# A change to a kernel

A Trainium2 kernel in raw Bass. Each change is traced through the code before it is run; then its result is given, and at the end why.

## The inputs

From the reference program:

~~~python
D_MODEL = 1024
BATCH = 1
SEQ = 256
DEPTH = 2
SSD_EXPAND = 2
SSD_D_INNER = SSD_EXPAND * D_MODEL
SSD_HEAD_DIM = 64
SSD_N_HEADS = SSD_D_INNER // SSD_HEAD_DIM
SSD_N_GROUPS = 4
SSD_HEADS_PER_GROUP = SSD_N_HEADS // SSD_N_GROUPS
SSD_D_STATE = 128
SSD_CONV_WIDTH = 4
SSD_CHUNK = 128
SSD_CONV_DIM = SSD_D_INNER + 2 * SSD_N_GROUPS * SSD_D_STATE
S5_WIDTH = D_MODEL
S5_GROUP = 16
S5_N_GROUPS = S5_WIDTH // S5_GROUP
S5_STATE = 64
S5_MIN_STEP = 0.001
S5_MAX_STEP = 0.1
S5_MAX_REAL = -1e-4
FFN_HIDDEN = 2816
RMS_EPS = 1e-6
IN_PROJ_DIM = SSD_D_INNER + SSD_CONV_DIM + SSD_N_HEADS + S5_WIDTH + 2 * D_MODEL
SPLITS = list(np.cumsum([SSD_D_INNER, SSD_CONV_DIM, SSD_N_HEADS, S5_WIDTH, D_MODEL]))
HEAD_DIM = 64
MIX_HEADS = 12
MIX_WIDTH = MIX_HEADS * HEAD_DIM
MEM_HEADS = 4
MEM_WIDTH = MEM_HEADS * HEAD_DIM
MEM_LEN = 256
CONV_WIDTH = 3
ROPE_DIM = HEAD_DIM // 4
ROPE_THETA = 500000.0
MOBA_BLOCK = 256
MOBA_TOPK = 3
MOBA_Q_CHUNK = 16
D_FF = 2816
N_EXPERTS = 8
def setup_inputs(seed=0):
    out = dict(first_inputs(seed))
    for name, value in second_inputs(seed + 1).items():
        if name != "x":
            out[name + "_2"] = value
    return out
def setup_inputs(seed=0):
    import zlib
    import numpy as np
    out = dict(_drawn_inputs(seed))
    spreads = {}
    factors = {'s5_lambda_re': 200.0,
     'ffn2_post_g': 2.894,
     's5_lambda_im': 22.128,
     's5_b_re': 32.28,
     's5_b_im': 29.122,
     's5_c_re': 30.408,
     's5_c_im': 27.168,
     's5_log_step': 24.528}
    for name, (base, spread) in spreads.items():
        noise = np.random.default_rng([zlib.crc32(name.encode()), seed]).standard_normal(out[name].shape)
        drawn = base * np.exp(spread * noise) if base else spread * noise
        out[name] = jnp.asarray(drawn.astype(out[name].dtype))
    for name, factor in factors.items():
        out[name] = (out[name] * factor).astype(out[name].dtype)
    return out
~~~

## The kernel

This version passes the check below. Parts that the changes do not touch are left out, as marked.

~~~python
from collections import defaultdict
from contextlib import ExitStack, contextmanager
import numpy as np
import concourse.bass as bass
from concourse import mybir
F32 = mybir.dt.float32
F32R = mybir.dt.float32r
BF16 = mybir.dt.bfloat16
I32 = mybir.dt.int32
ALU = mybir.AluOpType
ACT = mybir.ActivationFunctionType
AX_X = mybir.AxisListType.X
MULT, ADD, SUB, MIN, MAX, EQ = ALU.mult, ALU.add, ALU.subtract, ALU.min, ALU.max, ALU.is_equal
P = 128
T = 256
D = 1024
DT = D // P
DEPTH = 2
HID = 2816
STEPS = HID // 256
N_EXPERTS = 8
# ... lines 22 to 26 left out
RING = 3
# ... lines 28 to 30 left out
ALPHA = float((2 * DEPTH) ** 0.25)
# ... lines 32 to 49 left out
B_MEM, B_INA = 0, 4
# ... lines 51 to 59 left out
CONST = {}
def _layout():
    at = 0
    for name, n in (("ident", 128), ("ones", 128), ("tri", 384), ("before", 128), ("iota", 128),
                    ("blocks", 128), ("cmask", 2), ("swap", 128), ("freq", 1), ("first", 8)):
        CONST[name] = (at, n)
        at += n
    return at
CONST_COLS = _layout()
def constants():
    p = np.arange(P)
    c = np.zeros((P, CONST_COLS), np.float32)
    def put(name, a):
        at, n = CONST[name]
        c[:, at:at + n] = a
# ... lines 75 to 92 left out
    put("first", (N_EXPERTS - np.arange(N_EXPERTS))[None, :])
# ... lines 94 to 96 left out
PER = {
    "step": {
        "weights_ready": 3, "staged": 2, "chunk_used": 3, "gate_a": 1, "up_a": 1, "raw_a": 16, "raw_b": 16,
        "raw_c": 16, "hi_ready": 3, "silu_done": 2, "dve_step": 2},
    "expert": {
        "front_ready": 11, "back_ready": 11, "down_ready": 11, "x_ready": 2, "staged": 11, "hidden_ready": 11,
# ... lines 103 to 105 left out
        "down_in_1": 64, "down_in_2": 48, "hi_ready": 33, "xh_ready": 2, "moe_silu": 11, "kh_ready": 11,
        "dve_step": 1},
    "pass": {
        "front_ready": 88, "back_ready": 88, "down_ready": 88, "x_ready": 16, "staged": 88, "hidden_ready": 88,
# ... lines 110 to 112 left out
        "back_in_2": 768, "down_in_1": 512, "down_in_2": 384, "hi_ready": 264, "xh_ready": 16, "moe_silu": 88,
        "kh_ready": 88, "dve_step": 10},
    "layer": {
        "weights_ready": 123, "gains_in": 160, "prm_ready": 1, "scaled_ready": 6, "x_ready": 14, "staged": 76,
# ... lines 117 to 119 left out
        "group_sq": 4, "acc_read": 2, "chunk_used": 123, "prm_psum": 1, "turned": 12, "gate_a": 22, "up_a": 22,
# ... lines 121 to 126 left out
class Count:
# ... lines 128 to 138 left out
    def due(self, name, n=1):
        self.seen[name] += n
        return self._value(self.seen, name)
    def one(self, name):
        self.given[name] += 1
        return 1
# ... lines 145 to 151 left out
    def loop(self, eng, n, where):
        before = [dict(k) for k in (self.seen, self.given)]
        with eng.Fori(0, n) as i:
            self.loops.append((i, where))
            yield i
            self.loops.pop()
        for k, old in zip((self.seen, self.given), before):
            for name in list(k):
                delta = k[name] - old.get(name, 0)
                if delta:
                    assert PER[where].get(name) == delta, (where, name, delta)
                    if isinstance(n, int):
                        k[name] += delta * (n - 1)
        if not isinstance(n, int):
            self.loops.append((n - 1, where))
# ... lines 167 to 174 left out
def s5_at(k, first):
    t, odd = divmod(k - first, 2)
    return t if odd == 0 and 0 <= t < S5_TILES else None
def build(nc, a, out):
    ctx = ExitStack()
    with ctx:
# ... lines 181 to 183 left out
        w_hi = sb("w_hi", [P, RING, 2048], F32R)
        w_lo = sb("w_lo", [P, RING, 2048], F32R)
        H = sb("H", [P, 2, D])
        x_hi = sb("x_hi", [P, DT, T], F32R)
        x_lo = sb("x_lo", [P, DT, T], F32R)
# ... lines 189 to 193 left out
        U5 = sb("U5", [P, DT, T])
# ... lines 195 to 211 left out
        PS = ctx.enter_context(nc.psum_tensor("PS", [P, 8, 512], F32))
        ACC = PS[:, 0:4, :].rearrange("p b (u n) -> p (b u) n", u=2)
        ACC_FLAT = PS[:, 0:4, :].rearrange("p b n -> p (b n)")
        def cst(name, rows=P, lo=0, n=None):
            at, width = CONST[name]
            return con[0:rows, at + lo:at + (lo + n if n else width)]
        def wk(at, *shape):
            n = int(np.prod(shape))
            v = work[:, at:at + n]
            names = "abc"[:len(shape)]
            return v.rearrange(f"p ({' '.join(names)}) -> p {' '.join(names)}", **dict(zip(names, shape))) if len(shape) > 1 else v
        def flat(tiles):
            return tiles.rearrange("p k n -> p (k n)")
        squares = wk(0, DT, T)
        by_token = lambda tiles: flat(tiles).rearrange("p (t n) -> p t n", t=2)
# ... lines 227 to 229 left out
        merged = wk(2048, DT, T)
# ... lines 231 to 239 left out
        router = prm[:, 96:160].rearrange("p (k e) -> p k e", k=DT)
# ... lines 241 to 268 left out
        m1, m2 = (work[:, at:at + 512].rearrange("p (r q n) -> p r q n", r=2, q=4) for at in (6080, 6592))
        h5 = work[:, 7104:7104 + 8 * (CHUNKS + 1)].rearrange("p (q r n) -> p q r n", q=4, r=2)
        ins = flat(XC[:, 8:12, :]).rearrange("p (w n) -> p w n", w=8)
        tables = [flat(XC[:, at:at + 2, :]).rearrange("p (q r n) -> p q r n", q=4, r=2)
                  for at in (12, 16, 18, 20, 22, 16, 18, 12)]
# ... lines 274 to 290 left out
        names = ("raw_a raw_b raw_c hi_ready weights_ready chunk_used consts_in x_in params_in params_done "
                 "gains_in prm_psum prm_ready setup_done h_ready squared rooted xh_ready x_ready gain_in weighed scaled_ready turned logit_ready "
                 "gate_a up_a silu_done staged c_evicted tap_done silu_conv c_ready c_psum b_ready in_psum in_ready cv_ready "
# ... lines 294 to 303 left out
        LANDED = ("raw_a", "raw_b", "raw_c")
        MOE_SLOT = dict(zip(("front", "back", "down"), MOE_SLOTS))
        MOE_RAW = {"front": (raw[:, MOE_SLOT["front"], :], flat(XC[:, 8:16, :]), flat(XC[:, 0:8, :])),
                   "back": (raw[:, MOE_SLOT["back"], :], flat(XC[:, 16:24, :]), flat(G[:, 8:16, :])),
                   "down": (raw[:, MOE_SLOT["down"], :], flat(G[:, 0:8, :]), wk(0, 2048))}
        MOE_LANDED = {kind: (LANDED[slot], kind + "_in_1", kind + "_in_2") for kind, slot in MOE_SLOT.items()}
# ... lines 310 to 312 left out
        def chunk_r(w, row):
            return w[row:row + 256, :].rearrange("(k p) n -> p k n", p=P)
        @block.sync
        def _(sp):
            n = Count()
            def load(slot, src, cols=2048, alone=False):
                sp.wait_ge(s["weights_ready"], n.due("weights_ready"))
                if alone:
# ... lines 321 to 328 stand in the diff
                sp.dma_start(gain, row.to_broadcast([P, D])).then_inc(s["gain_in"], 16)
            def load_shift(row):
                sp.dma_start(shift, row.to_broadcast([P, D])).then_inc(s["gain_in"], 16)
            def ffn(gate, up, down, first=0):
                with n.loop(sp, STEPS - first, "step") as j:
                    ffn_step(gate, up, down, j * 256 + 256 * first)
            def load_block_2():
                sp.dma_start(x_tok, a["mem_2"][0].rearrange("(t p) d -> p t d", p=P)).then_inc(s["mem_in"], 16)
# ... lines 337 to 351 left out
            def load_params(l):
                for i, name in enumerate(("s5_lambda_re", "s5_lambda_im")):
# ... lines 354 to 363 left out
                for i, part in enumerate(("re", "im")):
                    sp.dma_start(b_raw[:, i, :, :], a["s5_b_" + part][l].rearrange("(q g) n c -> (g n) q c", g=2))\
                      .then_inc(s["params_in"], 16)
                    sp.dma_start(c_raw[:, i, :, :], a["s5_c_" + part][l].rearrange("(t g) c n -> (g c) t n", g=8))\
                      .then_inc(s["params_in"], 16)
            sp.dma_start(H[:, :, :], a["x"][0].rearrange("(t p) d -> p t d", p=P)).then_inc(s["x_in"], 16)
            sp.dma_start(con[:, :], a["consts"]).then_inc(s["consts_in"], 16)
# ... lines 371 to 377 stand in the diff
                    load_params(0)
                ffn(*ffn1, first=1)
                c = MIX
                z0, xbc0, dt0, u0, ga0 = 0, INNER, INNER + 3072, INNER + 3072 + 32, INNER + 3072 + 32 + D
                at = {"u": u0, "d": dt0, "x": xbc0, "g": ga0, "z": z0}
                for col in (at[kind] + 256 * i for kind, i in TICKS):
                    w = P if col == dt0 else 256
                    load(c % RING, chunk_c(a["w_in"][l], col, w), 8 * w, alone=(col == 0))
# ... lines 386 to 402 left out
                ffn_step(*ffn2, 0)
                sp.wait_ge(s["h_ready"], n.due("h_ready", 2))
                load_gain(a["ffn2_post_g"][l:l + 1, :])
                ffn_step(*ffn2, 256)
                if l < DEPTH - 1:
# ... lines 408 to 411 left out
                ffn(*ffn2, first=2)
# ... lines 413 to 431 left out
            ffn_step(*dense, 0)
# ... lines 433 to 435 left out
            ffn(*dense, first=1)
# ... lines 437 to 448 left out
            def load_half(kind, e, j, dst, landed):
                top = 512 if kind == "back" else 0
                for g in range(2):
                    col = HID * g + 256 * j
                    sp.dma_start(dst.rearrange("p (k g n) -> p k g n", k=4, g=2)[:, :, g, :],
                                 gu[e][top:top + 512, col:col + 256].rearrange("(k p) n -> p k n", p=P)).then_inc(s[landed], 16)
            def moe_load(kind, e, j):
# ... lines 456 to 461 left out
                if kind == "down":
# ... lines 463 to 467 left out
            def moe_loads(e, j, following=None):
                ahead, at = (e, j + 1) if j < STEPS - 1 else (following, 0)
                moe_load("front", ahead, at)
                moe_load("back", ahead, at)
                moe_load("down", e, j)
            for kind in ("front", "back"):
                sp.wait_ge(s["weights_ready"], n.due("weights_ready"))
                load_half(kind, 0, 0, MOE_RAW[kind][0], MOE_LANDED[kind][0])
            sp.wait_ge(s["weights_ready"], n.due("weights_ready"))
# ... lines 477 to 483 left out
            with n.loop(sp, passes, "pass"):
                moe_load("down", 0, 0)
# ... lines 486 to 488 left out
                with n.loop(sp, N_EXPERTS - 1, "expert") as e:
# ... lines 490 to 500 left out
        def _(pe):
            n = Count()
            mm = nc.tensor.matmul
            run = [0, 0]
            def warm(bank, count):
                for _ in range(count):
                    mm(PS[:, bank, 0:256], cst("ident"), con[:, 0:256], start=True, stop=True, skip_group_check=True)
            def product(dst, slot, hi, lo, w0, start):
# ... lines 509 to 518 stand in the diff
                if run[1] >= 2:
                    pe.wait_ge(s["c_evicted"], n.due("c_evicted"))
                bank = 4 + run[0] % 2
# ... lines 522 to 529 stand in the diff
                if waiting:
                    pe.wait_ge(s["c_evicted"], v)
                run[0] = run[1] = 0
            def r_tile(slot, kt, k):
                for o in range(DT):
                    last = product(ACC[:, o, :], slot, k_hi[:, k, :], k_lo[:, k, :], kt * D + o * P, False)
                return last
            def r_chunk(c, i):
                pe.wait_ge(s["weights_ready"], n.due("weights_ready"))
# ... lines 539 to 541 left out
                last.then_inc(s["chunk_used"], n.one("chunk_used"))
            def token_chunk(c, i, bank=0):
                slot = c % RING
                pe.wait_ge(s["weights_ready"], n.due("weights_ready"))
                for kt in range(2):
                    pe.wait_ge(s["staged"], n.due("staged"))
                    for t in range(2):
                        hi, lo = (x[:, (2 * i + kt) % 4, t * P:(t + 1) * P] for x in (k_hi, k_lo))
                        for left, right in ((hi, w_hi), (hi, w_lo), (lo, w_hi)):
                            for b in range(2):
                                last = mm(PS[:, bank + 2 * t + b, :], left, right[:, slot, kt * D + 512 * b:kt * D + 512 * (b + 1)],
                                          start=False, stop=True, skip_group_check=True)
                last.then_inc(s["chunk_used"], n.one("chunk_used"))
            def turn_stream(src, event):
                for t in range(2):
                    pe.wait_ge(s[event], n.due(event))
                    for k in range(DT):
                        last = nc.tensor.transpose(ACC[:, k, t * P:(t + 1) * P], src[:, t, k * P:(k + 1) * P], cst("ident"))
                        if t and k % 2:
                            last.then_inc(s["turned"], n.one("turned"))
            def zero_acc(bank=0):
                for b in range(bank, bank + 4):
                    mm(PS[:, b, :], zero_bf[0:1, :], zero_bf[0:1, 0:1].to_broadcast([1, 512]), start=True, stop=True,
                       skip_group_check=True)
            def sum_features(src, bank, tiles=DT):
                for k in range(tiles):
                    last = mm(PS[:, bank, 0:T], cst("ones"), src[:, k, :], start=(k == 0), stop=(k == tiles - 1))
                return last
            def turn_row(dst, src):
                return mm(dst, src, cst("ident", 32, 0, 32), start=True, stop=True, skip_group_check=True)
            def turn_s5_rows():
                pe.wait_ge(s["s5_ready"], n.due("s5_ready"))
                for j, row in enumerate((0, 1, 2, 3, 4, 5, 9)):
                    turn_row(PS[:, 7, 32 * j:32 * j + 32], s5row[:, row, :])
# ... lines 576 to 586 stand in the diff
                    if turned:
# ... lines 588 to 594 stand in the diff
                    turn_s5_rows()
                    step(turned=True)
                with n.loop(pe, STEPS - 2 - S5_ROWS_AT if rows else STEPS - 1, "step"):
                    step()
            def s5_turn(t):
                pe.wait_ge(s["c_ready"], n.due("c_ready"))
                if t:
                    pe.wait_ge(s["local_masked"], n.due("local_masked"))
# ... lines 603 to 613 left out
            def s5_in(t):
                cv = cvecs[t % 2]
                pe.wait_ge(s["cv_ready"], n.due("cv_ready"))
                for r in range(2):
                    for q in range(4):
                        last = mm(PS[32 * q:32 * q + 32, 6, 0:P], bvecs[:, 4 * r, 32 * q:32 * q + 32],
                                  cv[:, q, 5 * r:5 * r + 4, :].rearrange("p k n -> p (k n)"), start=(r == 0), stop=(r == 1),
                                  skip_group_check=True)
                last.then_inc(s["local_psum"], n.one("local_psum"))
                pe.wait_ge(s["in_ready"], n.due("in_ready"))
                for k in range(4):
                    for r in range(2):
                        for q in range(4):
                            o = 32 * q
                            last = mm(PS[:, q, r * CHUNKS:(r + 1) * CHUNKS], ins[o:o + 32, 4 * r + k, :],
                                      phases[o:o + 32, t, 3 - k, :], start=(k == 0 and r == 0), stop=(k == 3),
                                      skip_group_check=True)
                last.then_inc(s["e_psum"], n.one("e_psum"))
            def s5_out(t):
# ... lines 633 to 636 left out
                for d in range(4):
                    mm(PS[:, 7, d * CHUNKS:T], local[:, d, :], phases[:, t, 0:4 - d, :].rearrange("p j n -> p (j n)"),
                       start=(d == 0), stop=False, skip_group_check=True)
                for i in range(4):
                    for r in range(2):
                        for q in range(4):
                            last = mm(PS[32 * q:32 * q + 32, 7, i * CHUNKS:(i + 1) * CHUNKS], cv[:, q, 5 * r + i + 1, :],
                                      h5[:, q, r, 0:CHUNKS], start=False, stop=(r == 1), skip_group_check=True)
                last.then_inc(s["y5_psum"], n.one("y5_psum"))
            def ssd_prepare(i):
# ... lines 647 to 652 left out
                if i % 2 == 0:
                    if g:
                        pe.wait_ge(s["gm_ready"], n.due("gm_ready"))
                    mm(PS[:, 2, 0:T], XC[:, 16 + g, 0:P], XC[:, 20 + g, :], start=True, stop=True, skip_group_check=True)
                    mm(PS[:, 2, T:T + P], XC[:, 16 + g, P:T], XC[:, 20 + g, P:T], start=False, stop=True,
                       skip_group_check=True).then_inc(s["gm_psum"], n.one("gm_psum"))
                if i:
                    pe.wait_ge(s["decay_ready"], n.due("decay_ready", 4))
                for h in range(4):
                    last = mm(PS[:, h // 2, (h % 2) * T:(h % 2 + 1) * T],
                              cst("ident", 32, 4 * i + h, 1).to_broadcast([32, P]), dt_rows[:, 4, :],
                              start=(h % 2 == 0), stop=True, skip_group_check=True)
# ... lines 665 to 673 left out
            def ssd_output(i):
                if i == 7:
                    pe.wait_ge(s["xt_ready"], n.due("xt_ready"))
                for u in range(2):
                    if i >= 1:
                        pe.wait_ge(s["y_ready"], n.due("y_ready"))
                    for hh in range(2):
# ... lines 681 to 683 left out
                        mm(PS[o:o + 64, 6 + u, 0:T], w[:, u * P + o:u * P + o + 64], d[:, 0:T],
                           start=True, stop=True, skip_group_check=True)
                        last = mm(PS[o:o + 64, 6 + u, P:T], w[:, T + u * P + o:T + u * P + o + 64], d[:, T:T + P],
                                  start=False, stop=True, skip_group_check=True)
                    last.then_inc(s["y_psum"], n.one("y_psum"))
            def mixer():
                for k, (kind, i) in enumerate(TICKS):
                    c_chunk(MIX + k, *((1, P) if kind == "d" else ()), fresh=(k == 0))
                    for first, part in ((1, s5_turn), (4, s5_out), (2, s5_in)):
                        t = s5_at(k, first)
                        if t is not None:
                            part(t)
                    if MIX + k == C_Z - 1:
# ... lines 697 to 699 left out
                        for j, (row, lo) in enumerate(((3, 0), (3, P), (4, 0), (4, P), (1, 0))):
# ... lines 701 to 707 left out
                warm(0, 5)
                end_run()
                n.due("gm_ready")
                n.due("decay_ready", 4)
                for g in range(GROUPS):
                    if g == 2:
                        pe.wait_ge(s["y_ready"], n.due("y_ready", 2))
                    pe.wait_ge(s["group_sq"], n.due("group_sq"))
                    sum_features(group_squares[g % 2], 4 + g, 4).then_inc(s["group_sum"], n.one("group_sum"))
# ... lines 717 to 722 stand in the diff
                        pe.wait_ge(s["acc_read"], n.due("acc_read"))
                        zero_acc()
                    if kind == "b":
                        r_chunk(C_G + k, i)
                    else:
                        c_chunk(C_G + k)
                end_run(waiting=True)
                n.due("acc_read")
                warm(6, 10)
                zero_acc(4)
                for i in range(4):
                    token_chunk(C_OUT + i, i, 4)
            pe.sem_inc(s["chunk_used"], RING)
            n.given["chunk_used"] += RING
# ... lines 737 to 743 stand in the diff
                last.then_inc(s["prm_psum"], n.one("prm_psum"))
                pe.wait_ge(s["prm_ready"], n.due("prm_ready"))
                turn_stream(scaled, "scaled_ready")
                ffn(rows=True)
                warm(4, 16)
                turn_stream(scaled, "scaled_ready")
                mixer()
# ... lines 751 to 756 stand in the diff
                    whi, wlo = (x[:, slot, k * 256:(k + 1) * 256] for x in (w_hi, w_lo))
                    mm(dst, hi, whi, start=(k == 0), stop=False, skip_group_check=True)
                    mm(dst, lo, whi, start=False, stop=False, skip_group_check=True)
                    last = mm(dst, hi, wlo, start=False, stop=True, skip_group_check=True)
                return last
            def v_chunk(c):
                if run[1] >= 2:
                    pe.wait_ge(s["c_evicted"], n.due("c_evicted"))
                bank = 4 + run[0] % 2
                run[0] += 1
                run[1] += 1
                pe.wait_ge(s["weights_ready"], n.due("weights_ready"))
                for t in range(2):
                    last = row_tile(PS[:, bank, t * T:(t + 1) * T], c % RING, t)
                last.then_inc(s["chunk_used"], n.one("chunk_used"))
            def turn_tokens(src):
                for k in range(DT):
# ... lines 774 to 776 left out
                    if k % 2:
                        last.then_inc(s["turned"], n.one("turned"))
            def attention(heads, wait):
                pairs = len(heads) // 2
                def scores(p):
                    if p >= 2:
                        pe.wait_ge(s["att_exp"], n.due("att_exp"))
                    for t in range(2):
                        for u in range(2):
                            q, k, o = heads[2 * p + u][0], heads[2 * p + u][1], 64 * u
                            last = mm(PS[:, 2 * (p % 2) + u, t * T:(t + 1) * T], q[o:o + 64, t * P:(t + 1) * P],
                                      k[o:o + 64, :], start=(t == 0), stop=True, skip_group_check=True)
# ... lines 789 to 797 left out
                def outputs(p):
# ... lines 799 to 801 left out
                    for kt in range(2):
                        for u in range(2):
                            vals, col = heads[2 * p + u][2:4]
                            last = mm(PS[64 * u:64 * u + 64, 6 + p % 2, 0:T], vals[:, kt, col:col + 64], probs_t[:, u, kt, :],
                                      start=(kt == 0), stop=(kt == 1), skip_group_check=True)
# ... lines 807 to 809 left out
                for p in range(pairs):
# ... lines 811 to 813 left out
                        scores(p + 2)
                    if p == 0:
                        warm(6, wait)
                    turn(p)
                outputs(pairs - 1)
                n.due("att_exp", 2)
                n.due("att_evicted", 2)
            n.due("h_ready", 6 * DEPTH)
            pe.wait_ge(s["mem_in"], n.due("mem_in", 16))
            turn_tokens(x_tok)
            for l in range(2):
                c_chunk(B_MEM + 2 * l, fresh=(l == 0))
                if l:
                    pe.wait_ge(s["h_ready"], n.peek("h_ready", 2))
                    pe.wait_ge(s["params2_in"], n.due("params2_in", 16 * 4))
                    nc.tensor.transpose(PS[:, 7, 0:ROWS2], prm_rows[0:ROWS2, 0, :], cst("ident", ROWS2, 0, ROWS2))\
                      .then_inc(s["prm_psum"], n.one("prm_psum"))
                    turn_stream(H, "h_ready")
                v_chunk(B_MEM + 2 * l + 1)
            for i in range(10):
                c_chunk(B_INA + i, fresh=(i == 0))
            end_run(waiting=True)
            pe.wait_ge(s["prm_ready"], n.due("prm_ready"))
            attention(heads_a, 15)
            zero_acc()
            for i in range(4):
                token_chunk(B_WO1 + i, i)
            warm(4, 16)
            turn_stream(H, "h_ready")
            ffn()
            warm(4, 16)
            turn_stream(H, "h_ready")
            swaps = [0]
            def swap(tiles):
                for t in tiles:
                    if swaps[0] >= 2:
                        pe.wait_ge(s["roped"], n.due("roped"))
                    mm(PS[:, 6 + swaps[0] % 2, 0:T], cst("swap"), XC[:, t, :], start=True, stop=True)\
                      .then_inc(s["rope_psum"], n.one("rope_psum"))
                    swaps[0] += 1
            for i in range(10):
                if 3 <= i < 6:
                    v_chunk(B_KV + i)
                else:
                    c_chunk(B_KV + i, fresh=(i == 0))
                swap(rope_at.get(i, ()))
            end_run(waiting=True)
            warm(0, 8)
# ... lines 862 to 864 left out
            zero_acc()
            for i in range(4):
                token_chunk(B_WO2 + i, i)
            warm(4, 16)
            turn_stream(H, "h_ready")
            for b in range(4):
                pe.wait_ge(s["logit_ready"], n.due("logit_ready"))
                for k in (2 * b, 2 * b + 1):
                    for t in range(2):
                        last = mm(PS[:, 4, 8 * t:8 * t + 8], squares[:, k, t * P:(t + 1) * P], router[:, k, :],
                                  start=(t == 0 and k == 0), stop=(k == DT - 1), skip_group_check=True)
            last.then_inc(s["logits"], n.one("logits"))
            warm(6, 4)
            pe.wait_ge(s["masks_ready"], n.due("masks_ready"))
            for t in range(2):
                mm(PS[:, 5, 8 * t:8 * t + 8], cst("before"), chosen[:, t, :], start=(t == 0), stop=True,
                   skip_group_check=True)
            mm(PS[:, 5, 8:16], cst("ones"), chosen[:, 0, :], start=False, stop=True, skip_group_check=True)
            for t in range(2):
                last = mm(PS[:, 5, 16:24], cst("ones"), chosen[:, t, :], start=False, stop=True, skip_group_check=True)
            last.then_inc(s["ranks"], n.one("ranks"))
            warm(6, 3)
            pe.wait_ge(s["routed"], n.due("routed"))
            passes = pe.value_load(n_pass[0:1, :].bitcast(I32), min_val=1, max_val=2)
            def gather(turned=True):
                if not turned:
                    pe.wait_ge(s["picked"], n.due("picked"))
                for k in range(DT):
                    for t in range(2):
                        last = mm(PS[:, 2 + k // 4, (k % 4) * P:(k % 4 + 1) * P], H[:, t, k * P:(k + 1) * P],
                                  pick[:, t, :], start=(k % 4 == 0 and t == 0), stop=(t == 1), skip_group_check=True)
# ... lines 896 to 902 left out
            def zero_sum():
                for b in range(2):
                    mm(PS[:, b, :], zero_bf[0:1, :], zero_bf[0:1, 0:1].to_broadcast([1, 512]), start=True, stop=True,
                       skip_group_check=True)
            def half(kind, k0):
                slot = MOE_SLOT[kind]
                pe.wait_ge(s[kind + "_ready"], n.due(kind + "_ready"))
                for k in range(4):
                    hi, lo = (x[:, k0 + k, 0:P] for x in (x_hi, x_lo))
                    whi, wlo = (x[:, slot, 512 * k:512 * k + 512] for x in (w_hi, w_lo))
                    for left, right in ((hi, whi), (lo, whi), (hi, wlo)):
                        last = mm(PS[:, 4, :], left, right, start=(k0 + k == 0 and right is whi and left is hi), stop=True,
                                  skip_group_check=True)
# ... lines 916 to 926 left out
            def down():
                d_ = MOE_SLOT["down"]
                pe.wait_ge(s["down_ready"], n.due("down_ready"))
                pe.wait_ge(s["staged"], n.due("staged"))
                for kt in range(2):
                    hi, lo = k_hi[:, kt, 0:P], k_lo[:, kt, 0:P]
                    for b in range(2):
                        whi, wlo = (w[:, d_, kt * D + 512 * b:kt * D + 512 * (b + 1)] for w in (w_hi, w_lo))
                        mm(PS[:, b, :], hi, whi, start=False, stop=True, skip_group_check=True)
                        mm(PS[:, b, :], lo, whi, start=False, stop=True, skip_group_check=True)
                        last = mm(PS[:, b, :], hi, wlo, start=False, stop=True, skip_group_check=True)
                last.then_inc(s["down_used"], n.one("down_used"))
            def scatter_sum():
                pe.wait_ge(s["y_copied"], n.due("y_copied"))
                pe.wait_ge(s["scatter_ready"], n.due("scatter_ready"))
                for bank, t, b in ((2, 0, 0), (3, 0, 1), (7, 1, 0), (5, 1, 1)):
                    last = mm(PS[:, bank, :], scatter[:, t * P:(t + 1) * P], y_exp[:, 512 * b:512 * (b + 1)],
                              start=True, stop=True, skip_group_check=True)
                last.then_inc(s["scattered"], n.one("scattered"))
            def step(gathers=False, turns=False, scatters=False):
                pe.wait_ge(s["hidden_ready"], n.due("hidden_ready"))
                front()
                if scatters:
                    scatter_sum()
                    zero_sum()
                turn_hidden()
                if turns:
                    turn_scatter()
                if gathers:
                    gather()
                back()
                if scatters:
                    pe.wait_ge(s["sum_added"], n.due("sum_added"))
                down()
# ... lines 961 to 965 left out
            pe.wait_ge(s["weights_ready"], n.due("weights_ready", 2))
            with n.loop(pe, passes, "pass"):
                pe.wait_ge(s["sum_added"], n.due("sum_added"))
                gather(turned=False)
                zero_sum()
                warm(6, 4)
                pe.wait_ge(s["x_ready"], n.due("x_ready", 2))
# ... lines 973 to 975 left out
                with n.loop(pe, N_EXPERTS - 1, "expert"):
                    with n.loop(pe, STEPS - 3, "moe_step"):
                        step()
                    step(turns=True, gathers=True)
                    pe.wait_ge(s["x_ready"], n.due("x_ready", 2))
                    step()
                    step(scatters=True)
                with n.loop(pe, STEPS - 3, "moe_step"):
# ... lines 984 to 986 left out
                warm(3, 8)
                down()
                scatter_sum()
        @block.scalar
        def _(act):
# ... lines 992 to 995 left out
            def convert(slot, transfers=1):
                act.wait_ge(s[LANDED[slot]], n.due(LANDED[slot], 16 * transfers))
                act.wait_ge(s["chunk_used"], n.due("chunk_used"))
                pos[0] += 1
                fn(w_hi[:, slot, :], raw[:, slot, :], ACT.Copy).then_inc(s["hi_ready"], n.one("hi_ready"))
            def wait_used(c):
                act.wait_ge(s["chunk_used"], n.peek("chunk_used", c - pos[0]))
# ... lines 1003 to 1011 left out
            def pre_norm(g0, slots):
# ... lines 1013 to 1022 left out
                for b in range(4):
                    act.wait_ge(s["turned"], n.due("turned"))
                    for k in (2 * b, 2 * b + 1):
                        last = fn(x_hi[:, k, :], ACC[:, k, :], ACT.Copy, scale=prm[:, g0 + k:g0 + k + 1])
                    last.then_inc(s["xh_ready"], n.one("xh_ready"))
                for slot in slots[-2:]:
                    convert(slot)
# ... lines 1030 to 1036 left out
            def ffn(parts={}):
                def step(slots):
                    act.wait_ge(s["gate_a"], n.due("gate_a"))
                    fn(act_out[:, 0, :], PS[:, 4, 0:T], ACT.Silu).then_inc(s["silu_done"], n.one("silu_done"))
                    wait_used(pos[0] + 1)
                    fn(act_out[:, 1, :], PS[:, 6, 0:T], ACT.Silu).then_inc(s["silu_done"], n.one("silu_done"))
                    for slot in range(slots):
                        convert(slot)
                    n.due("staged", 2)
                done = 0
                for j in sorted({*parts, STEPS - 2}):
                    with n.loop(act, j + 1 - done, "step"):
# ... lines 1049 to 1054 left out
            def evict(dst, func):
                wait_used(pos[0] + 1)
                fn(dst, PS[:, 4 + run[0] % 2, :].rearrange("p (u n) -> p u n", u=2), func)\
# ... lines 1058 to 1088 left out
            def s5_inputs(t):
                act.wait_ge(s["in_psum"], n.due("in_psum"))
                view = lambda x: x.rearrange("p (w g n) -> p w g n", w=8, g=2)
                src, dst = view(PS[:, 0:2, :].rearrange("p b n -> p (b n)")), view(ins.rearrange("p w n -> p (w n)"))
                for g in range(2):
                    last = fn(dst[:, :, g, :], src[:, :, g, :], ACT.Identity, scale=cst("cmask")[:, g:g + 1])
# ... lines 1095 to 1154 left out
            def mixer():
                run[0] = 0
                for k, (kind, i) in enumerate(TICKS):
# ... lines 1158 to 1162 left out
                    for first, part in ((2, s5_inputs), (3, s5_diagonal), (0, s5_masked), (5, gelu)):
                        t = s5_at(k, first)
# ... lines 1165 to 1211 left out
                for i in range(2):
                    fn(x_hi[:, 4 * i:4 * i + 4, :], U5[:, 4 * i:4 * i + 4, :], ACT.Copy)\
                        .then_inc(s["xh_ready"], n.one("xh_ready"))
# ... lines 1215 to 1218 left out
                for k, (kind, i) in enumerate(GLU_ORDER):
# ... lines 1220 to 1232 left out
            for l in range(DEPTH):
# ... lines 1234 to 1244 left out
            def split_stream(bank=0):
                for b in range(4):
                    act.wait_ge(s["turned"], n.due("turned"))
                    fn(flat(x_hi[:, 2 * b:2 * b + 2, :]), PS[:, bank + b, :], ACT.Copy)\
                        .then_inc(s["xh_ready"], n.one("xh_ready"))
# ... lines 1250 to 1291 left out
            for l in range(2):
                for i in range(2):
# ... lines 1294 to 1298 left out
                    convert((B_MEM + 2 * l + i) % RING)
# ... lines 1300 to 1322 left out
            for b in range(4):
                act.wait_ge(s["turned"], n.due("turned"))
# ... lines 1325 to 1330 left out
            def expert_inputs():
                act.wait_ge(s["gathered"], n.due("gathered"))
                for i in range(2):
                    fn(x_hi[:, 4 * i:4 * i + 4, 0:P], PS[:, 2 + i, :].rearrange("p (k n) -> p k n", n=P), ACT.Copy)\
                        .then_inc(s["xh_ready"], n.one("xh_ready"))
# ... lines 1336 to 1338 left out
            def high(kind, j):
                landed, used = MOE_LANDED[kind][j % 3], kind + "_used"
                act.wait_ge(s[landed], n.due(landed, 16 if kind == "down" else 32))
                act.wait_ge(s[used], n.due(used))
                fn(w_hi[:, MOE_SLOT[kind], :], MOE_RAW[kind][j % 3], ACT.Copy).then_inc(s["hi_ready"], n.one("hi_ready"))
# ... lines 1344 to 1354 left out
            def step(j, inputs=False, turns=False, copies=False):
                hidden_high()
                high("front", (j + 1) % STEPS)
                silu()
                if inputs:
                    expert_inputs()
                if turns:
                    scatter_copy()
                high("back", (j + 1) % STEPS)
                if copies:
                    y_copy()
                high("down", j)
            act.wait_ge(s["chunk_used"], n.due("chunk_used"))
            with n.loop(act, passes, "pass"):
                expert_inputs()
                high("down", 0)
# ... lines 1371 to 1374 left out
                with n.loop(act, N_EXPERTS - 1, "expert"):
# ... lines 1376 to 1387 left out
        def _(dve):
# ... lines 1389 to 1395 left out
            def convert(slot):
                dve.wait_ge(s["hi_ready"], n.due("hi_ready"))
                tt(w_lo[:, slot, :], raw[:, slot, :], w_hi[:, slot, :].bitcast(F32), SUB)\
                    .then_inc(s["weights_ready"], n.one("weights_ready"))
                n.due("chunk_used")
                pos[0] += 1
            def wait_used(c):
                dve.wait_ge(s["chunk_used"], n.peek("chunk_used", c - pos[0]))
            def low_parts(src):
                for i in range(2):
                    dve.wait_ge(s["xh_ready"], n.due("xh_ready"))
                    tt(x_lo[:, 4 * i:4 * i + 4, :], src[:, 4 * i:4 * i + 4, :], x_hi[:, 4 * i:4 * i + 4, :].bitcast(F32), SUB)\
                        .then_inc(s["x_ready"], n.one("x_ready"))
# ... lines 1409 to 1411 left out
            def pre_norm(g0, slots):
# ... lines 1413 to 1420 left out
                for b in range(4):
                    dve.wait_ge(s["xh_ready"], n.due("xh_ready"))
                    for k in (2 * b, 2 * b + 1):
                        ins = stt(x_lo[:, k, :], ACC[:, k, :], prm[:, g0 + k:g0 + k + 1], x_hi[:, k, :].bitcast(F32), MULT, SUB)
                    ins.then_inc(s["x_ready"], n.one("x_ready"))
                for slot in slots[-2:]:
                    convert(slot)
# ... lines 1428 to 1437 left out
            def stage_k(k, make, tokens=T):
                make(k_hi[:, k, 0:tokens])
                then(make(stage[:, k % 2, 0:tokens]))
                tt(k_lo[:, k, 0:tokens], stage[:, k % 2, 0:tokens], k_hi[:, k, 0:tokens].bitcast(F32), SUB)\
                    .then_inc(s["staged"], n.one("staged"))
            def ffn(parts={}):
                def step(slots):
                    for u in range(2):
                        dve.wait_ge(s["silu_done"], n.due("silu_done"))
                        if u == 0:
                            dve.wait_ge(s["up_a"], n.due("up_a"))
                        else:
                            wait_used(pos[0] + 2)
                        stage_k(u, lambda dst: tt(dst, act_out[:, u, :], PS[:, 5 + 2 * u, 0:T], MULT))
                    for slot in range(slots):
                        convert(slot)
                done = 0
                for j in sorted({*parts, STEPS - 2}):
                    with n.loop(dve, j + 1 - done, "step"):
# ... lines 1457 to 1520 left out
            def s5_turns():
                x, k, lo = turns
                for half, at in ((slice(0, 8), cst("iota", P, 0, 8)), (slice(8, 16), cst("iota")[:, 0:64:8])):
                    at = at[:, None, :].to_broadcast([P, 32, 8])
                    tt(x[:, :, half], at, s5c[:, 1, :, None].to_broadcast([P, 32, 8]), MULT)
                    ins = tt(lo[:, :, half], at, s5c[:, 2, :, None].to_broadcast([P, 32, 8]), MULT)
# ... lines 1527 to 1558 left out
            def s5_projections():
                re, im = power[:, 0], power[:, 1]
                turned = lambda x: x.rearrange("p k q -> p q k")
                v.tensor_copy(powers_a[:, :, 0:4], turned(re[:, 0:4, :]))
                v.tensor_copy(powers_a[:, :, 4:8], turned(im[:, 0:4, :]))
                ts(powers_b[:, :, 0:4], turned(im[:, 0:4, :]), -1.0, None, MULT)
                v.tensor_copy(powers_b[:, :, 4:8], turned(re[:, 0:4, :]))
# ... lines 1566 to 1570 left out
                tt(projections[:, :, 0:5], turned(wide_scr[0]), turned(wide_scr[1]), ADD)
                stt(projections[:, :, 5:10], turned(wide_scr[2]), -1.0, turned(wide_scr[3]), MULT, ADD)
# ... lines 1573 to 1597 left out
            def s5_table(t):
# ... lines 1599 to 1602 left out
                dst = tables[t].rearrange("p q r (h l) -> p q (r h) l", l=8)
                tt(dst, high_a[:, q, :, None].to_broadcast([P, 4, 16, 8]), low_cos[:, q, None, :].to_broadcast([P, 4, 16, 8]), MULT)
                then(tt(tmp, high_b[:, q, :, None].to_broadcast([P, 4, 16, 8]), low_sin[:, q, None, :].to_broadcast([P, 4, 16, 8]), MULT))
                then(tt(dst, dst, tmp, ADD))
# ... lines 1607 to 1681 left out
            def stage_a(i):
# ... lines 1683 to 1687 left out
                for u in range(2):
                    t = 2 * i + u
                    stage_k(t % 4, lambda dst: stt(dst, XC[:, t, :], prm[:, 48 + t:49 + t],
# ... lines 1691 to 1705 left out
            def mixer():
                for k, (kind, i) in enumerate(TICKS):
# ... lines 1708 to 1751 left out
                for k, (kind, i) in enumerate(GLU_ORDER):
                    if kind == "g":
# ... lines 1754 to 1756 left out
                        for u in range(2):
                            stage_k((2 * i + u) % 4, lambda dst: tt(dst, conv_out[:, i % 2, u, :],
# ... lines 1759 to 1777 left out
            dve.sem_inc(s["weights_ready"], RING)
            n.given["weights_ready"] += RING
# ... lines 1780 to 1782 left out
            for l in range(DEPTH):
                pre_norm(0, (2,) if l else (0, 1, 2))
                pos[0] = -1
                tables_at = lambda *tiles: tuple((lambda t=t: s5_table(t)) for t in tiles)
# ... lines 1787 to 1798 left out
            def split_stream(bank=0):
                for b in range(4):
                    dve.wait_ge(s["xh_ready"], n.due("xh_ready"))
                    tt(flat(x_lo[:, 2 * b:2 * b + 2, :]), PS[:, bank + b, :], flat(x_hi[:, 2 * b:2 * b + 2, :]).bitcast(F32), SUB)\
                        .then_inc(s["x_ready"], n.one("x_ready"))
# ... lines 1804 to 1857 left out
            for c in range(4):
                if c == 3:
                    split_stream()
                convert((B_MEM + c) % RING)
# ... lines 1862 to 1891 left out
            def rope(tiles):
# ... lines 1893 to 1906 left out
            first = cst("first")[:, None, :].to_broadcast([P, 2, N_EXPERTS])
# ... lines 1908 to 1958 left out
            def expert_inputs():
                for i in range(2):
                    dve.wait_ge(s["xh_ready"], n.due("xh_ready"))
                    tt(x_lo[:, 4 * i:4 * i + 4, 0:P], PS[:, 2 + i, :].rearrange("p (k n) -> p k n", n=P),
                       x_hi[:, 4 * i:4 * i + 4, 0:P].bitcast(F32), SUB).then_inc(s["x_ready"], n.one("x_ready"))
            def low(kind, j):
                slot, ready = MOE_SLOT[kind], kind + "_ready"
# ... lines 1966 to 1986 left out
            def step(j, inputs=False, adds=False):
                hidden_low()
                if adds:
                    add_bank_5()
                low("front", (j + 1) % STEPS)
                if inputs:
                    expert_inputs()
                hidden()
                low("back", (j + 1) % STEPS)
                low("down", j)
                if adds:
                    add_rest()
# ... lines 1999 to 2091 left out
~~~

## The check

Each version is built for the chip and then run in the instruction-level simulator with its race detector on. The run must end, and the outputs must be finite and agree with the reference within bounds. A version can fail by a data race, a semaphore race, a deadlock, NaN or inf, wrong values, a read of memory that it has not written, or a refusal by the build. The simulator fills memory that was never written with NaN and refuses most reads of bytes that still belong to an earlier tile.

## Change 1, to the kernel above

~~~diff
--- before.py
+++ after.py
@@ -321,8 +321,10 @@
                     sp.sem_inc(s["sp_waited"], 1)
                 sp.dma_start(raw[:, slot, 0:cols].rearrange("p (k n) -> p k n", k=src.shape[1]), src)\
                   .then_inc(s[LANDED[slot]], 16)
-            def ffn_step(gate, up, down, at):
+            def ffn_step(gate, up, down, at, alone=False):
                 load(0, gate[:, bass.ds(at, 256)].rearrange("(k p) n -> p k n", p=P))
+                if alone:
+                    sp.wait_ge(s[LANDED[0]], 16)
                 load(1, up[:, bass.ds(at, 256)].rearrange("(k p) n -> p k n", p=P))
                 load(2, down[bass.ds(at, 256), :].rearrange("(k p) n -> p k n", p=P))
             def load_gain(row):
@@ -371,7 +373,7 @@
             load_gains(0)
             for l in range(DEPTH):
                 ffn1 = a["ffn1_w_gate"][l], a["ffn1_w_up"][l], a["ffn1_w_down"][l]
-                ffn_step(*ffn1, 0)
+                ffn_step(*ffn1, 0, alone=(l == 0))
                 sp.wait_ge(s["h_ready"], n.due("h_ready", 2))
                 load_gain(a["ffn1_post_g"][l:l + 1, :])
                 if l == 0:
@@ -509,10 +511,24 @@
                 mm(dst, w_hi[:, slot, w0:w0 + P], hi, start=start, stop=False, skip_group_check=True)
                 mm(dst, w_lo[:, slot, w0:w0 + P], hi, start=False, stop=False, skip_group_check=True)
                 return mm(dst, w_hi[:, slot, w0:w0 + P], lo, start=False, stop=True, skip_group_check=True)
-            def col_tile(dst, slot, u, width=256, tokens=T, fresh=False):
+            def first_tiles(dsts, slot, width=256, banks=1):
                 for k in range(DT):
-                    if fresh and k % 2 == 0:
+                    if k % 2 == 0:
+                        pe.wait_ge(s["xh_ready"], n.due("xh_ready"))
+                    for u, dst in enumerate(dsts):
+                        w0 = k * width + u * P
+                        mm(dst, w_hi[:, slot, w0:w0 + P], x_hi[:, k, :], start=(k == 0 and u < banks), stop=False,
+                           skip_group_check=True)
+                        mm(dst, w_lo[:, slot, w0:w0 + P], x_hi[:, k, :], start=False, stop=False, skip_group_check=True)
+                ends = []
+                for k in range(DT):
+                    if k % 2 == 0:
                         pe.wait_ge(s["x_ready"], n.due("x_ready"))
+                    ends = [mm(dst, w_hi[:, slot, k * width + u * P:k * width + (u + 1) * P], x_lo[:, k, :], start=False,
+                               stop=(k == DT - 1), skip_group_check=True) for u, dst in enumerate(dsts)]
+                return ends
+            def col_tile(dst, slot, u, width=256, tokens=T):
+                for k in range(DT):
                     last = product(dst, slot, x_hi[:, k, 0:tokens], x_lo[:, k, 0:tokens], k * width + u * P, k == 0)
                 return last
             def c_chunk(c, tiles=2, width=256, fresh=False):
@@ -522,8 +538,11 @@
                 run[0] += 1
                 run[1] += 1
                 pe.wait_ge(s["weights_ready"], n.due("weights_ready"))
-                for u in range(tiles):
-                    last = col_tile(PS[:, bank, u * T:(u + 1) * T], c % RING, u, width, fresh=fresh and u == 0)
+                if fresh:
+                    last = first_tiles([PS[:, bank, u * T:(u + 1) * T] for u in range(tiles)], c % RING, width)[-1]
+                else:
+                    for u in range(tiles):
+                        last = col_tile(PS[:, bank, u * T:(u + 1) * T], c % RING, u, width)
                 last.then_inc(s["chunk_used"], n.one("chunk_used"))
             def end_run(waiting=False):
                 v = n.due("c_evicted", min(2, run[1]))
@@ -576,11 +595,19 @@
                 nc.tensor.transpose(PS[:, 7, 224:240], s5row[0:16, 6, :], cst("ident", 16, 0, 16))\
                   .then_inc(s["s5_psum"], n.one("s5_psum"))
             def ffn(rows=False):
-                def step(first=False, turned=False):
+                def first_step():
                     pe.wait_ge(s["weights_ready"], n.due("weights_ready"))
-                    col_tile(PS[:, 4, 0:T], 0, 0, fresh=first).then_inc(s["gate_a"], n.one("gate_a"))
-                    if first:
-                        zero_acc()
+                    gate_a, gate_b = first_tiles([PS[:, 4, 0:T], PS[:, 6, 0:T]], 0, banks=2)
+                    gate_a.then_inc(s["gate_a"], n.one("gate_a"))
+                    gate_b.then_inc(s["chunk_used"], n.one("chunk_used"))
+                    zero_acc()
+                    pe.wait_ge(s["weights_ready"], n.due("weights_ready"))
+                    col_tile(PS[:, 5, 0:T], 1, 0).then_inc(s["up_a"], n.one("up_a"))
+                    col_tile(PS[:, 7, 0:T], 1, 1).then_inc(s["chunk_used"], n.one("chunk_used"))
+                    token_chunk(2, 0)
+                def step(turned=False):
+                    pe.wait_ge(s["weights_ready"], n.due("weights_ready"))
+                    col_tile(PS[:, 4, 0:T], 0, 0).then_inc(s["gate_a"], n.one("gate_a"))
                     pe.wait_ge(s["weights_ready"], n.due("weights_ready"))
                     col_tile(PS[:, 5, 0:T], 1, 0).then_inc(s["up_a"], n.one("up_a"))
                     col_tile(PS[:, 6, 0:T], 0, 1).then_inc(s["chunk_used"], n.one("chunk_used"))
@@ -588,7 +615,7 @@
                         pe.wait_ge(s["s5c_ready"], n.due("s5c_ready"))
                     col_tile(PS[:, 7, 0:T], 1, 1).then_inc(s["chunk_used"], n.one("chunk_used"))
                     token_chunk(2, 0)
-                step(first=True)
+                first_step()
                 if rows:
                     with n.loop(pe, S5_ROWS_AT, "step"):
                         step()
@@ -717,6 +744,7 @@
                 zero_acc()
                 for i in range(8):
                     r_chunk(C_A + i, i)
+                n.due("xh_ready", 2)
                 pe.wait_ge(s["x_ready"], n.due("x_ready", 2))
                 for k, (kind, i) in enumerate(GLU_ORDER):
                     if (kind, i) == ("b", 0):
@@ -737,7 +765,9 @@
             n.due("weights_ready", RING)
             pe.wait_ge(s["consts_in"], 16)
             pe.wait_ge(s["setup_done"], n.due("setup_done"))
-            with n.loop(pe, DEPTH, "layer"):
+            for l in range(DEPTH):
+                if l == 0:
+                    warm(4, 4)
                 pe.wait_ge(s["gains_in"], n.due("gains_in", 16 * 10))
                 for i in range(2):
                     last = nc.tensor.transpose(PS[:, 7, 96 * i:96 * i + 96], prm_rows[0:96, i, :], cst("ident", 96, 0, 96))
@@ -751,6 +781,8 @@
                 warm(0, 16)
                 turn_stream(scaled, "scaled_ready")
                 ffn()
+                if l + 1 < DEPTH:
+                    warm(4, 16)
             def row_tile(dst, slot, t):
                 for k in range(DT):
                     hi, lo = (x[:, k, t * P:(t + 1) * P] for x in (x_hi, x_lo))
~~~

### Trace

1. The hunks, in order.
   - SP `ffn_step` gains `alone`; it adds `sp.wait_ge(s[LANDED[0]], 16)`, that is `raw_a`, between load 0 and load 1.
   - The SP layer body passes `alone=(l == 0)` for ffn1.
   - PE `first_tiles` is new (`xh_ready`, `x_ready`, slot weights, `x_hi`, `x_lo`); `col_tile` loses `fresh`.
   - `c_chunk` with `fresh` uses `first_tiles`, with two outputs in one bank.
   - PE `ffn` gets `first_step`: banks 4 and 6, then `zero_acc` on 0-3, then banks 5 and 7, then `token_chunk`.
   - PE GLU adds `n.due("xh_ready", 2)` with no wait.
   - PE `n.loop(pe, DEPTH, "layer")` becomes a Python `for`, with `warm(4, 4)` at l = 0.
   - `warm(4, 16)` follows ffn2 at l = 0.

2. SP wait. Could the absolute value 16 be met by the wrong increment, or never? The first ffn step issues `load(0, ...)`, whose DMA does `.then_inc(s[LANDED[slot]], 16)` on `raw_a`. No later `raw_a` load can be issued before SP passes this wait. The Trainium skill's DMA page says that only the full 16 means all data has landed, and warns about two DMAs in flight on one semaphore; here one is in flight. The load itself waits for `weights_ready`, which DVE seeds with `dve.sem_inc(s["weights_ready"], RING)`. SP waits for nothing that depends on loads 1 or 2. The wait closes.

3. `first_tiles` counts. Each call takes four `xh_ready` values at k = 0, 2, 4, 6 and four `x_ready` values. Do the PE's `xh_ready` values match ACT's increments?
   - Per layer, `x_ready` is 14: ffn1 4, mixer 4, GLU 2, ffn2 4, which agrees with `PER["layer"]`.
   - ACT gives `xh_ready` in the same places: four per `pre_norm`, and two for `U5` with `for i in range(2)`. The new `n.due("xh_ready", 2)` takes those two.
   - Layer 0 therefore ends at 14 and layer 1 at 28.
   - Afterwards each `split_stream` gives 4 to both semaphores, and the fresh chunks (B_MEM l = 0, B_INA, `ffn`, B_KV) take 4 of each. DVE waits for one `xh_ready` for each `x_ready`, so the two counts stay paired.
   - In the MoE part the PE waits on `x_ready` only, so a PE `xh_ready` count left behind is not used.
   The counts close.

4. Data read under those waits. ACT writes `x_hi[:, k, :]` for k = 2b and 2b+1, and the increment is on the second write. The PE waits at each even k and reads k and k+1. For k = 6 it has waited for the fourth value. DVE already consumes the same pair on the same event. `x_lo` is read only in the second pass, under `x_ready` at each even k, incremented after DVE's write of 2b+1. The one `weights_ready` wait covers `w_hi` and `w_lo` of the slot: DVE's convert runs after `hi_ready` and then increments `weights_ready`. The later overwrite of `x_hi` by ACT needs a later `turned`, issued by the PE after these matmuls, or the U5 stage, which follows the mixer chunks. No unordered access is seen.

5. PSUM bits in `c_chunk` with `fresh`, `banks=1`. dst 0 is columns 0-255 and dst 1 columns 256-511 of one bank.
   - k = 0: u = 0 high part with start=True clears the bits of the whole bank and overwrites columns 0-255; its low-weight product adds. u = 1 has start=False on columns whose bits are clear, so it overwrites; its second product adds.
   - k = 1, k = 7 and the second pass add everywhere.
   Does u = 1 add onto stale data? The Trainium skill's PSUM page states that `first_mm` clears the 2 KiB bank over the written quadrants and a later matmul without it overwrites where the bit is clear; it names the idiom with disjoint columns. All four quadrants are written by both. A start on u = 1 would have erased the partial sum; it is False. The values are right.

6. PSUM bits in `first_step`, `banks=2`. dst 0 is bank 4, dst 1 bank 6; both use start=True at k = 0, in different banks. Each then gets 8 × 2 products and 8 products with `x_lo`, all accumulating. The three products are the same as in `product`, only reordered. `ends` holds the k = 7 pair, in order gate_a, gate_b, and matmuls complete in program order.

7. Semaphore order in `first_step`. Formerly up_a preceded gate_b; now gate_b's `chunk_used` comes first. Does a consumer take the first `chunk_used` as proof of up_a? ACT waits for `gate_a`, reads bank 4, then `wait_used(pos[0] + 1)` and reads bank 6: gate_b is complete there. DVE for u = 0 waits for `up_a` explicitly and reads bank 5; for u = 1 it uses `wait_used(pos[0] + 2)`, which is the bank 7 product. ACT's convert of slot 0 needs the first `chunk_used`: both gate tiles have been read. Slot 1 needs the second: both up tiles precede it. Slot 2's comes from `token_chunk`. Each remains sound, and three are given as before.

8. `zero_acc()` after the gate tiles. All four `x_ready` have been waited for, so DVE's reads of ACC for b = 0..3 are finished, and ACT's reads precede through `xh_ready`. In the old order it likewise stood after these waits.

9. Bank 6 is now written earlier, before the up tiles. Can an earlier reader of it be live?
   - ffn1, l = 0: no printed earlier consumer of bank 6.
   - ffn2: `token_chunk(C_OUT + i, i, 4)` fills 4-7. The PE then passes two `scaled_ready` waits in `turn_stream`; the normalised stream needs the mixer output of both token halves. The post-norm lines are left out, but bank 4 already rested on this dependence.
   - ffn1, l = 1: the last `token_chunk` waited for both `staged` values, so DVE had read 5 and 7, and ACT 4 and 6.
   - Third block `ffn()`: attention outputs in 6 and 7 precede `turn_stream(H, "h_ready")`.
   While the PE writes 4 and 6, ACT and DVE read 0-3; these are different banks, so no collision.

10. The unrolled layer. Nested `n.loop` assertions compare deltas of the step body: `weights_ready` 3, `staged` 2, `chunk_used` 3, `gate_a` 1, `up_a` 1. `step` keeps those numbers. `first_step` is outside the loops, as was the first step. The waits become absolute, e.g. `gains_in` 160 and then 320. Python state: `run` is reset by both `end_run` calls in the layer, so l = 1 starts from bank 4 with no needless wait. ACT, DVE and SP already unroll the layers. Post-loop `n.due("h_ready", 6 * DEPTH)` is unchanged. Without the "layer" loop no PER entry is needed for the PE's new `xh_ready` key in the layer.

11. The new warms. `warm(4, 4)` follows `consts_in` and `setup_done`, reads `con[:, 0:256]`, and writes bank 4, which nothing printed reads then. Does `warm(4, 16)` after ffn2 collide with a reader of bank 4? The preceding `token_chunk` took both `staged`, after ACT's silu of bank 4. Post-norm reads are of ACC, banks 0-3. The next group in bank 4 opens with start=True, so nothing remains.

12. Deadlock. The PE waits for `xh_ready` after issuing all `turned` increments; ACT's and DVE's loops need only `turned`, `prm` and `xh_ready`. The later converts in `pre_norm` are consumed by later PE waits. No cycle is formed.

13. Weighing. No fault is established. The riskiest access is the early write of bank 6 and the shared-bank interleaving; the first is closed by the two `scaled_ready` waits in `turn_stream` and by `staged`, the second by `start=(k == 0 and u < banks)`. The omitted post-norm lines leave a small doubt. The forecast is a pass.

Verdict before the run: it passes the check (chance of passing: 88 in 100).

### Result

The version failed with a data race.

~~~text
PsumBankConflict: PSUM bank conflict (core 0): PE WRITE(PS) and the earlier DVE READ(PS) both use PSUM bank 4, partitions 0-31, and nothing orders them: the earlier instruction is DVE instruction #1611 and engine PE is only synchronized with DVE instructions through #1606.
Prior Instruction I-18920 : DVE TensorTensor wait:S[xh_ready]>=29 out=[dt.float32r@x_lo_set:[[2048, 128], [1, 512]]] in=[dt.float32@PS_set+2048:[[4096, 128], [1, 512]], dt.float32@x_hi_set:[[2048, 128], [1, 512]]] op=AluOpType.subtract  update:S[x_ready]++1
Current Instruction I-10590 :  PE Matmult wait:S[xh_ready]>=29 out=[dt.float32@PS_set+2048:[[4096, 128], [1, 256]]] in=[dt.float32r@x_hi_set:[[2048, 128], [1, 256]], dt.float32r@w_hi_set:[[6144, 128], [1, 128]]] start_tensor_calc=True stop_tensor_calc=False tile_size=(128, 128) tile_position=(0, 0) 
~~~

## Trying a fix

The message says a PE matmul with start set writes bank 4 and nothing orders it after DVE instruction #1611, a subtract into `x_lo` that reads the bank; PE is ordered only through DVE #1606. Both instructions wait for `xh_ready` at 29: two layers gave 14 each, so this is the first value after them, the `x_tok` turn before `c_chunk(B_MEM)`. Its DVE input `PS_set+2048` is bank 4, so the left-out transpose line of `turn_tokens` likely targets banks 4 to 7, not ACC. The old `col_tile` waited for `x_ready` before its first product; `first_tiles` waits only for `xh_ready`, ACT's event. PE needs DVE's first `x_ready` before this start. The other fresh chunks follow `turn_stream` into banks 0-3, so a wait at this call suffices and leaves their reordering whole.

~~~diff
--- before.py
+++ after.py
@@ -854,4 +854,5 @@
             pe.wait_ge(s["mem_in"], n.due("mem_in", 16))
             turn_tokens(x_tok)
+            pe.wait_ge(s["x_ready"], n.peek("x_ready", 1))
             for l in range(2):
                 c_chunk(B_MEM + 2 * l, fresh=(l == 0))
~~~

The wait for `x_ready` at 29 follows DVE's read of bank 4, and the chunk writes no other bank; bank 5 is first written after all four `x_ready` waits. `peek` takes nothing from the count, so later waits keep their values. DVE needs only `turned` and `xh_ready` for this event, both independent of the chunk, so no cycle forms. The left-out body of `peek` and a later hidden conflict are the remaining risks, and both look small. Chance of passing: 88 in 100.

The patched version passed the check.

The run confirms that PE waiting for the first `x_ready` orders bank 4; nothing was run on a chip. It cures the fault. The chunk's first products lose their overlap with DVE's first subtraction, which their shared bank forbids. That `turn_tokens` fills banks 4 to 7, and that `peek` takes no count, were readings of left-out lines. The wait could also stand in `first_tiles`, before its first start, but there it would also hold back the fresh calls whose source is in banks 0-3, which do not need it.

## Why change 1 failed

The deciding rule, from the Trainium skill's PSUM page, is that two engines must not touch one bank × quadrant unordered. Before the change, `if fresh and k % 2 == 0` in `col_tile` put the `x_ready` wait, and with it DVE's read, ahead of the first product. A chip is exposed to harm (not run): the page gives `PSUM_COLLISION` and wrong reads, and the start matmul may overwrite data DVE still needs.

The trace in hindsight. No step visited the memory block for banks. Step 5 examined the accumulation bits of a fresh `c_chunk` but never asked who still read its bank. Step 4 treated `xh_ready` purely as a guard on SBUF `x_hi`, so its "No unordered access is seen" is false for bank 4. Step 9 asked the bank question only for `ffn`, and its "ACT and DVE read 0-3" carries over only to streams turned into `ACC`.

The `x_ready` wait, now moved behind the first pass, had a second job, releasing the PSUM source from DVE. The printed `def split_stream(bank=0)` reads `bank + b` for b = 0 to 3. Any nonzero start that fits eight banks is 1 to 4, and each such range contains bank 4. `turn_stream` always writes `ACC`, so the separate `turn_tokens`, just before `c_chunk(B_MEM ...)`, was the candidate for the other banks. With `run[0]` at 0, the chunk's bank is 4.

Step 3's totals of 14 and 28 are right. Step 13's ranking falls with the omission.

To carry over. When a matmul's first wait moves from the later of two drain events to the earlier, check at each call site whether the output bank is the one the later engine is still reading, not only whether the operands are ready.
